# A change to a kernel

A Trainium2 kernel in raw Bass. Each change is traced through the code before it is run; then its result is given, and at the end why.

## The inputs

From the reference program:

~~~python
D_MODEL = 1024
BATCH = 1
SEQ = 256
DEPTH = 2
GRID_W = 64
CTX_LEN = 256
HEAD_DIM = 64
Q_BLOCK = 128
ROPE_THETA = 10000.0
EPS = 1e-6
M_INIT = -1e30
M_HEADS = 4
M_HEAD_DIM = 128
M_WIDTH = M_HEADS * M_HEAD_DIM
M_CHUNK = 128
CONV_K = 3
G_HEADS = 8
G_KV_HEADS = 2
W_HEADS = 8
W_KV_HEADS = 2
WINDOW = 128
N_HEADS = 8
NB_ROWS = 8
NB_COLS = 16
N_BRANCH = 4
BRANCH_WIDTH = 512
N_EXPERTS = 32
N_GROUPS = 4
EXPERTS_PER_GROUP = N_EXPERTS // N_GROUPS
TOP_K = 2
D_EXPERT = 512
MOE_BLOCK = 128
PROJ_WIDTHS = (M_WIDTH, M_WIDTH, M_WIDTH, M_WIDTH, 4 * M_HEADS,
               G_HEADS * HEAD_DIM, G_KV_HEADS * HEAD_DIM, G_KV_HEADS * HEAD_DIM,
               W_HEADS * HEAD_DIM, W_KV_HEADS * HEAD_DIM, W_KV_HEADS * HEAD_DIM,
               N_HEADS * HEAD_DIM, N_HEADS * HEAD_DIM, N_HEADS * HEAD_DIM,
               N_BRANCH * D_MODEL)
N_PROJ = sum(PROJ_WIDTHS)
kernel_name = 'hybrid_mlstm_gqa_swa_natten_moe_dit_block'
_drawn_inputs = setup_inputs
def setup_inputs(seed: int = 0) -> dict:
    key = jax.random.key(seed)
    ks = jax.random.split(key, 32)
    f32 = jnp.float32
    L, D = DEPTH, D_MODEL
    def nrm(k, shape, scale):
        return jax.random.normal(k, shape, f32) * scale
    gate_base = jnp.array([-1.0, 3.0], f32).reshape(1, 1, 2, 1)
    return {
        'x': nrm(ks[0], (BATCH, SEQ, D), 1.0),
        'c': nrm(ks[1], (BATCH, D), 1.0),
        'ctx': nrm(ks[2], (BATCH, CTX_LEN, D), 1.0),
        'c_ctx': nrm(ks[3], (D,), 1.0),
        'w_mod': nrm(ks[4], (L, D, 6 * D), 0.5 * D ** -0.5),
        'b_mod': nrm(ks[5], (L, 6 * D), 0.02),
        'norm1_g': 1.0 + nrm(ks[6], (L, D), 0.05),
        'norm2_g': 1.0 + nrm(ks[7], (L, D), 0.05),
        'w_in': nrm(ks[8], (L, D, N_PROJ), D ** -0.5),
        'm_conv_w': nrm(ks[9], (L, CONV_K, 2 * M_WIDTH), CONV_K ** -0.5),
        'm_conv_b': nrm(ks[10], (L, 2 * M_WIDTH), 0.02),
        'm_gate_b': gate_base + nrm(ks[11], (L, 2, 2, M_HEADS), 0.2),
        'm_norm_g': 1.0 + nrm(ks[12], (L, M_WIDTH), 0.05),
        'g_qnorm': 1.0 + nrm(ks[13], (L, HEAD_DIM), 0.05),
        'g_knorm': 1.0 + nrm(ks[14], (L, HEAD_DIM), 0.05),
        'w_sink': nrm(ks[15], (L, W_HEADS), 0.5),
        'n_rel_bias': nrm(ks[16], (L, N_HEADS, 2 * NB_ROWS - 1, 2 * NB_COLS - 1), 0.5),
        'w_branch': nrm(ks[17], (L, N_BRANCH, BRANCH_WIDTH, D), BRANCH_WIDTH ** -0.5),
        'w_out': nrm(ks[18], (L, D, D), D ** -0.5),
        'w_router': nrm(ks[19], (D, N_EXPERTS), D ** -0.5),
        'router_bias': nrm(ks[20], (N_EXPERTS,), 0.01),
        'e_gate': nrm(ks[21], (L, N_EXPERTS, D, D_EXPERT), D ** -0.5),
        'e_up': nrm(ks[22], (L, N_EXPERTS, D, D_EXPERT), D ** -0.5),
        'e_down': nrm(ks[23], (L, N_EXPERTS, D_EXPERT, D), D_EXPERT ** -0.5),
        'final_g': 1.0 + nrm(ks[24], (D,), 0.05),
    }
def setup_inputs(seed=0):
    import zlib
    import numpy as np
    out = dict(_drawn_inputs(seed))
    spreads = {}
    factors = {'m_conv_b': 12.215,
     'g_qnorm': 3.029,
     'g_knorm': 2.696,
     'w_sink': 30.399,
     'n_rel_bias': 3.141}
    for name, (base, spread) in spreads.items():
        noise = np.random.default_rng([zlib.crc32(name.encode()), seed]).standard_normal(out[name].shape)
        drawn = base * np.exp(spread * noise) if base else spread * noise
        out[name] = __import__('jax').numpy.asarray(drawn.astype(out[name].dtype))
    for name, factor in factors.items():
        out[name] = (out[name] * factor).astype(out[name].dtype)
    return out
~~~

## The kernel

This version passes the check below. Parts that the changes do not touch are left out, as marked.

~~~python
from contextlib import ExitStack
import numpy as np
import concourse.bass as bass
from concourse import mybir
F32 = mybir.dt.float32
I32 = mybir.dt.int32
U32 = mybir.dt.uint32
ALU = mybir.AluOpType
ACT = mybir.ActivationFunctionType
AX = mybir.AxisListType
P = 128
D = 1024
# ... lines 13 to 20 left out
KT_D = D // P
# ... lines 22 to 196 left out
def hybrid_moe_kernel(nc, ins, out):
# ... lines 198 to 200 left out
    with ctx:
# ... lines 202 to 210 left out
        craw = sb("craw", [P, 2, KT_D])
        csil = sb("csil", [P, 2, KT_D])
# ... lines 213 to 300 left out
        ss = small[:, 0:4]
# ... lines 302 to 317 left out
        ready_table = sb("ready_table", [P, 1])
# ... lines 319 to 332 left out
        c_loaded = sem("c_loaded")
        x_tile = [sem(f"x_tile{t}") for t in range(4)]
        x_var = sem("x_var")
        x_std = sem("x_std")
# ... lines 337 to 349 left out
        csil_ready = sem("csil_ready")
# ... lines 351 to 360 left out
        var_ready = sem("var_ready")
# ... lines 362 to 571 left out
        def _(sp):
            sp.dma_start(craw[:, 0, :], ins["c"]).then_inc(c_loaded, 16)
            sp.dma_start(craw[:, 1, :], ins["c_ctx"]).then_inc(c_loaded, 16)
            for l in range(L):
                for at, (dst, src, wait, arrived) in enumerate(blocks[l]):
# ... lines 577 to 582 left out
                    if (l, at) == (0, 3):
                        for t in range(4):
                            for h, name in enumerate(("x", "ctx")):
                                sp.dma_start(X[h * HALF:h * HALF + HALF, t, :],
                                             ins[name][0, t * HALF:t * HALF + HALF, :]).then_inc(x_tile[t], 16)
# ... lines 588 to 773 left out
                        put(2 * i + j, j)
                fetch(EXPERTS - 1, 1)
                for e in range(EXPERTS - 4, EXPERTS):
                    put(e, e % 2)
                step.n = base + EXPERTS - 4
                pool.wait_ge(cnt_ready, l + 1)
                most = pool.value_load(cnt_i[0:1, l, EXPERTS:EXPERTS + 1], min_val=0, max_val=TOK)
                for j in range(2):
                    pool.wait_ge(ys_stored[j], stored_before(l + 1))
                def fetch_outputs(rows_):
                    if l < L - 1:
                        for t in range(4):
                            for k in range(2):
                                at = dest_i[:, l, 4 * k + t:4 * k + t + 1].bitcast(U32)
                                dst = (XE, YS)[k][:, t, :] if t < 2 else YG[:, 2 * (t - 2) + k, :]
                                pool.indirect_dma_start(dst, None, rows_, bass.IndirectOffsetOnAxis(at, 0)).then_inc(yg_full[t], 16)
                        return
                    pool.wait_ge(both_halves, 1)
                    for u in range(2):
                        for k in range(2):
                            at = dest2[:, 2 * k + u:2 * k + u + 1].bitcast(U32)
                            pool.indirect_dma_start((XE, YS)[k][:, u, :], None, rows_,
                                                    bass.IndirectOffsetOnAxis(at, 0)).then_inc(yg_full[u], 16)
                pool.wait_ge(dest_ready, l + 1)
                with pool.If(most > cap):
                    pool.wait_ge(slots_cleared, 16 * sum(N_BLK))
                    for k in range(2):
                        for t in range(4):
                            pool.indirect_dma_start(
                                slot_dram[l], bass.IndirectOffsetOnAxis(dest_i[0:PN, l, 4 * k + t:4 * k + t + 1].bitcast(U32), 0),
                                tokid[0:PN, 4 * l + t:4 * l + t + 1], None).then_inc(slots_written[l], 16)
                    pool.wait_ge(slots_written[l], 128)
                    pool.memset(XE[:, 0, :], 0.0).then_inc(ov_zero[l], 1)
                    pool.wait_ge(ov_zero[l], 1)
                    n_rows = (N_BLK[l] - 1) * cap * EXPERTS // P
                    pool.dma_start(ys_dram[l][cap * EXPERTS:, :].rearrange("(a p) d -> p a d", p=P),
                                   XE[:, 0:1, :].to_broadcast([P, n_rows, D])).then_inc(ov_cleared[l], 16)
                    pool.wait_ge(ov_cleared[l], 16)
                    with pool.Fori(1, N_BLK[l]) as b:
                        with pool.Fori(0, EXPERTS) as e:
                            have = pool.value_load(cnt_i[0:1, l, bass.ds(e, 1)], min_val=0, max_val=TOK)
                            with pool.If(have > b * cap):
                                n = pool.snap(n_ov, min_val=0, max_val=4096)
                                row = b * (cap * EXPERTS) + e
                                slots = slot_dram[l].rearrange("(r e) o -> r (e o)", e=EXPERTS)
                                pool.dma_start(idx[0:cap, 0:1], slots[bass.ds(b * cap, cap), bass.ds(e, 1)],
                                               allow_slow_non_contiguous=True).then_inc(ovi, 16)
                                wait_alone(pool, (ovi, 16 * n + 16))
                                pool.indirect_dma_start(XE[0:cap, 0, :], None, h2_dram[l],
                                                        bass.IndirectOffsetOnAxis(idx[0:cap, 0:1].bitcast(U32), 0),
                                                        bounds_check=4 * PN - 1, oob_is_err=False).then_inc(ovx, 16)
                                for c, w in enumerate(("e_gate", "e_up", "e_down")):
                                    if c == 2:
                                        wait_alone(pool, (ov_g, n + 1))
                                    dst = (OVA, OVB, OVA)[c].rearrange("p (k n) -> p k n", k=8 if c < 2 else 4)
                                    order = "a (p k) n -> p (a k) n" if c < 2 or TILED[l] else "a (k p) n -> p (a k) n"
                                    src = ins[w][l, bass.ds(e, 1)].rearrange(order, p=P)
                                    pool.dma_start(dst, src).then_inc(ov_w[c], 16)
                                wait_alone(pool, (ov_yd, n + 1))
                                ysv = ys_dram[l].rearrange("(r e) d -> r e d", e=EXPERTS)
                                for hf in range(2):
                                    part = YS[0:cap, 0:1, hf * 512:hf * 512 + 512]
                                    pool.dma_start(ysv[bass.ds(b * cap, cap), bass.ds(e, 1), hf * 512:hf * 512 + 512],
                                                   part).then_inc(ov_st, 16)
                                pool.wait_ge(ov_st, 32 * n + 32)
                                pool.reg_add(n_ov, n_ov, 1)
                    fetch_outputs(ys_dram[l])
                with pool.Else():
                    fetch_outputs(ys_dram[l][0:cap * EXPERTS, :])
        @block.scalar
        def _(act):
            step = Steps(act, act_step)
            n_ov = act.alloc_register("act_overflows")
            act.reg_mov(n_ov, 0)
            def evac(g, dst, src, func=ACT.Copy, scale=1.0):
                bank = dense_wait(act, g)
                act.activation(dst, src(bank), func, scale=scale).then_inc(dense_free[g % N_DENSE], 1)
            def scale_first(l, t):
                y0, _, w0, _ = fetched(l, t)
                act.wait_ge(yg_full[t], 32 * (l + 1))
# ... lines 854 to 859 stand in the diff
                NQ = qt * P
                def part_evac(n):
                    evac(G[l, "mod_p", n], PART[n % 2], lambda b: b[:, :])
                def mod_evac(n):
                    at = 512 * MOD_ORDER[n]
                    evac(G[l, "mod_a", n], MODA[:, at:at + 512], lambda b: b[:, :])
                def square(t):
# ... lines 867 to 872 stand in the diff
                part_evac(2)
                if l:
                    scale_first(l - 1, 0)
                mod_evac(1)
# ... lines 877 to 885 stand in the diff
                    scale_first(l - 1, 3)
                    square(1)
                    square(2)
                    square(3)
# ... lines 890 to 901 stand in the diff
                        dst = HT[:, 4 * hf:4 * hf + 4, :].rearrange("p k (s t c) -> p k s t c", s=2, t=4)[:, :, :, t, :]
                        evac(G[l, "ht", 2 * t + hf], dst,
                             lambda b: b[:, :].rearrange("p (k s c) -> p k s c", k=4, s=2))
                for n, (T_, cols) in enumerate([(QT[:, j, 0:NQ], j) for j in range(4)] + [(KT[:, j, :], j) for j in range(4)]):
                    act.wait_ge(conv_ready, 8 * l + n + 1)
                    act.activation(T_, T_, ACT.Silu).then_inc(act_evac, 1)
                evac(G[l, "mif_parts", 0], IF_PARTS, lambda b: b[:, :])
                for t in range(4):
                    evac(G[l, "mv", t], V[:, t, :], lambda b: b[:, :])
                if l == 0:
                    act.wait_ge(par_loaded, N_PAR)
                act.wait_ge(fabs_ready, l + 1)
                step(act.activation(fe, fabs, ACT.Exp, scale=-1.0))
                act.activation(fe, fe, ACT.Ln, bias=1.0).then_inc(fln_ready, 1)
                def pt_evac(a, w):
                    act.wait_ge(pt_full, a + 1)
                    dst = A_PT[:, a % 2, :]
                    if a >= 2:
                        act.wait_ge(o_full, a - 1)
                    act.activation(dst[:, 0:w], ps[6 + a % 2][:, 0:w], ACT.Copy).then_inc(pt_ready[a % 2], 1)
                for t in range(qt):
                    evac(G[l, "mo", t], SGO[:, t, :], lambda b: b[:, :], ACT.Tanh, scale=0.5)
                def spread_evac(h):
                    if h >= 2:
                        act.wait_ge(cb_used, MH * l + h - 1)
                    for d in range(2):
                        g = G[l, "cb", 2 * h + d]
                        evac(g, CBS[:, h % 2, d, :], lambda b: b[:, :])
                        act.wait_ge(dense_free[g % N_DENSE], (g // N_DENSE + 1))
                    act.sem_inc(cb_ready, 1)
                def out_transposed(b):
                    for t in range(qt):
                        evac(G[l, "ot" + b, t], OT[b][:, :, t * P:t * P + P],
                             lambda b_: b_[:, :].rearrange("p (k c) -> p k c", k=4))
                def operands_transposed(b):
                    for t in range(qt):
                        evac(G[l, "qt" + b, t], SET[b]["QT"][:, :, t * P:t * P + P],
                             lambda b_: b_[:, :].rearrange("p (k c) -> p k c", k=4))
                    evac(G[l, "kt" + b, 0], SET[b]["KT1"], lambda b_: b_[:, :])
                def fill(b, i):
                    for k in due(l, b, i):
                        name, j = fill_groups(l, b)[k]
                        g = G[l, name, j]
                        if name[:4] == "gate":
                            if b != "A":
                                act.wait_ge(mg_done, 32 * l + 8 * (STAGES.index(b) - 1) + j + 1)
                            evac(g, SG[:, j, 0:NQ], lambda b_: b_[:, 0:NQ], ACT.Tanh, scale=0.5)
                        elif name == "nq":
                            evac(g, SET["D"]["QT"][:, j, 0:NQ], lambda b_: b_[:, 0:NQ])
                        elif name == "nk":
                            evac(g, SET["D"]["KT"][:, j, :], lambda b_: b_[:, :])
                        elif name == "nv":
                            evac(g, SET["D"]["V"][:, j, :], lambda b_: b_[:, :])
                        elif name in ("gq", "wq"):
                            evac(g, SET["BC"[name == "wq"]]["QN"][j].rearrange("p (j s c) -> p j s c", j=4, s=2),
                                 lambda b_: b_[:, :].rearrange("p (s j c) -> p j s c", s=2, j=4))
                        elif name in ("gkv", "wkv"):
                            evac(g, SET["BC"[name == "wkv"]]["KV"][:, j, :], lambda b_: b_[:, 0:256])
                a0, todo = ITEMS[l, "A"]
                spread_evac(0)
                for i in range(stage_steps(l, "A")):
                    if i < len(todo):
                        h, q = todo[i]
                        lat = q < 2
                        own = 0 if lat else 256
                        act.wait_ge(mx_ready, a0 + i + 1)
                        for d in range(2):
                            act.activation(DW[:, i % 2, d, own:own + 256], DW[:, i % 2, d, own:own + 256], ACT.Exp,
                                           bias=mx[:, i % 2, d, 3:4])
                            if lat:
                                act.activation(DW[:, i % 2, d, 256:512], CBS[:, h % 2, d, 256:512], ACT.Exp,
                                               bias=mx[:, i % 2, d, 3:4])
                            last = act.activation(guard[:, i % 2, d:d + 1], bb[:, q, 4 * d + h:4 * d + h + 1], ACT.Exp,
                                                  bias=mx[:, i % 2, d, 3:4], scale=-1.0)
                        last.then_inc(w_ready, 1)
                    if 1 <= i <= len(todo):
                        pt_evac(a0 + i - 1, 512 if todo[i - 1][1] < 2 else 256)
                    if i < len(todo) and spread_head(l, i) is not None:
                        spread_evac(spread_head(l, i))
                    if i == stage_steps(l, "A") - 1:
                        act.wait_ge(hss_ready, l + 1)
                        act.activation(hss[:, 0:4 * qt], hss[:, 0:4 * qt], ACT.Sqrt).then_inc(hstd_ready, 1)
                    fill("A", i)
                def attention(b, sqrt_at=None):
# ... lines 986 to 994 left out
                    def exponentials(i):
# ... lines 996 to 1001 left out
                        for hf in range(2):
                            last = act.activation(PB[:, hf, 0:512 - lo], SP_[:, hf, lo:512], ACT.Exp, bias=nms[:, at + hf:at + hf + 1],
                                                  scale=0.125, accum_out=rsum[:, at + hf:at + hf + 1])
                        last.then_inc(pair_exp, 1)
                    for i in range(n + 1):
# ... lines 1007 to 1010 left out
                        if i == sqrt_at:
                            act.wait_ge(bss_ready, l + 1)
                            act.activation(bss, bss, ACT.Sqrt).then_inc(bstd_ready, 1)
# ... lines 1014 to 1021 left out
                def deviation(t):
                    n = 4 * l + t + 1
                    act.wait_ge(x_mid, n)
                    act.activation(H2[0:PN, t, :], X[0:PN, t, :], ACT.Square,
                                   accum_out=ss[0:PN, t:t + 1]).then_inc(h2_sum_ready, 1)
                    act.wait_ge(h2_var_ready, n)
                    act.activation(ss[0:PN, t:t + 1], ss[0:PN, t:t + 1], ACT.Sqrt).then_inc(h2_std_ready, 1)
# ... lines 1029 to 1043 left out
                act.activation(ready_table[:, :], ones[:, 0:1], ACT.Sigmoid)
# ... lines 1045 to 1075 left out
            for u in range(2):
                act.wait_ge(x_done, 4 * (L - 1) + u + 1)
                act.activation(HTOK[:, u, :], X[:, u, :], ACT.Square, accum_out=ss[:, u:u + 1]).then_inc(ss_ready, 1)
                act.wait_ge(var_ready, L + u + 1)
                act.activation(ss[:, u:u + 1], ss[:, u:u + 1], ACT.Sqrt).then_inc(std_ready, 1)
        @block.tensor
        def _(pe):
            emitted = [0]
            def dense(g, mms):
                assert g == emitted[0], (g, emitted)
                emitted[0] += 1
                if g >= N_DENSE:
                    pe.wait_ge(dense_free[g % N_DENSE], g // N_DENSE)
                bank = ps[g % N_DENSE]
                ins_ = mms(bank)
                ins_.then_inc(dense_full, 1)
            def project_features(l, name, w, tiles, cols):
                for j in tiles:
                    def mms(bank):
                        for k in range(KT_D):
                            m = pe.matmul(bank[:, 0:cols], w[:, k, j * P:j * P + P], HT[:, k, 0:cols],
                                          start=k == 0, stop=k == KT_D - 1)
                        return m
                    dense(G[l, name, j], mms)
            def project_tokens(l, name, w, tiles, width):
                for t in tiles:
                    def mms(bank):
                        for k in range(KT_D):
                            m = pe.matmul(bank[:, 0:width], HT[:, k, t * P:t * P + P], w[:, k, 0:width],
                                          start=k == 0, stop=k == KT_D - 1)
                        return m
                    dense(G[l, name, t], mms)
            def keep_clock(n):
                for _ in range(n):
                    pe.matmul(ps[7][:, :], ident, consts[:, 0:512], start=True, stop=True)
            n_ov = pe.alloc_register("pe_overflows")
            pe.reg_mov(n_ov, 0)
            for l in range(L):
                PN = rows(l)
                qt = q_tiles(l)
                NQ = qt * P
                def modulation_sum(b, j):
                    pe.wait_ge(acc_ready, sum_index(l, b, j) + 1)
                    both = l < L - 1
                    def mms(bank):
                        for s in range(2):
                            at = s * HALF if both else 0
                            m = pe.matmul(bank[at:at + HALF, :], ones[:, 0:HALF], ACC[:, s, :],
                                          start=both or s == 0, stop=both or s == 1)
                        return m
                    dense(G[l, "sum" + b, j], mms)
                def modulation_parts(j):
                    pe.wait_ge(cs_ready, l + 1)
                    w = weights(pe, (l, "mod", j))
                    def mms(bank):
                        for k in range(KT_D):
                            t = 32 * (k % 4)
                            m = pe.matmul(bank[t:t + 32, :], CS[:, k, :], w[:, k, :], start=k < 4, stop=k >= 4)
                        return m
                    dense(G[l, "mod_p", j], mms)
                def modulation_row(j):
                    parts = G[l, "mod_p", j]
                    pe.wait_ge(pick_loaded, 16 * (l + 1))
                    pe.wait_ge(dense_free[parts % N_DENSE], parts // N_DENSE + 1)
                    def mms(bank):
                        pe.matmul(bank[:, :], PICK, PART[j % 2], start=True, stop=False)
                        if l:
                            pe.wait_ge(next_loaded, 32 * l)
                        else:
                            pe.wait_ge(mod_loaded, 32)
                        at = 512 * MOD_ORDER[j]
                        return pe.matmul(bank[:, :], one_row[:, :], MODA[0:1, at:at + 512], start=False, stop=True)
                    dense(G[l, "mod_a", j], mms)
                def transposes(g, srcs, pn=P):
                    def mms(bank):
                        for k, s in enumerate(srcs):
                            m = pe.transpose(bank[:, k * pn:k * pn + pn], s, ident[0:pn, 0:pn])
                        return m
                    dense(g, mms)
                modulation_parts(0)
                for n in range(4):
                    if n < 3:
                        modulation_parts(n + 1)
# ... lines 1159 to 1165 stand in the diff
                        transposes(G[l, "ht", 2 * t + hf], [HTOK[:, t, (4 * hf + k) * P:(4 * hf + k + 1) * P] for k in range(4)])
                    if l == 0 and t < 3:
                        keep_clock(1)
                def evacuated(last):
                    for g in range(last - N_DENSE + 1, last + 1):
                        pe.wait_ge(dense_free[g % N_DENSE], g // N_DENSE + 1)
                evacuated(G[l, "ht", 7])
                project_features(l, "mq", weights(pe, (l, "mq")), range(4), NQ)
                project_features(l, "mk", weights(pe, (l, "mk")), range(4), TOK)
                if l == 0:
                    pe.wait_ge(par_loaded, N_PAR)
                def gate_parts(bank):
                    for k in range(KT_D):
                        at = 32 * (k % 4)
                        m = pe.matmul(bank[at:at + 32, :], w_if[:, k, :, :].rearrange("p l c -> p (l c)"), HT[:, k, :], start=k < 4, stop=k >= 4)
                    return m
                dense(G[l, "mif_parts", 0], gate_parts)
                project_tokens(l, "mv", weights(pe, (l, "mv")), range(4), 512)
                parts = G[l, "mif_parts", 0]
                pe.wait_ge(dense_free[parts % N_DENSE], parts // N_DENSE + 1)
                def gate_rows(bank):
                    for t in range(4):
                        m = pe.matmul(bank[:, t * 16:t * 16 + 16], IF_PARTS[:, t * P:t * P + P], const("fold")[:, 16 * l:16 * l + 16],
                                      start=True, stop=True)
                    return m
                dense(G[l, "mif", 0], gate_rows)
                project_tokens(l, "mo", weights(pe, (l, "mo")), range(qt), 512)
                pe.wait_ge(lf_ready, l + 1)
                def running_sums(bank):
                    rows_ = bank[:, 0:32].rearrange("p (t c) -> p t c", t=4)
                    pe.matmul(rows_[:, :, 0:4], const("from_here"), lf[:, :, 0:4], start=True, stop=False)
                    pe.matmul(rows_[:, :, 4:8], const("up_to_here"), lf[:, :, 4:8], start=False, stop=False)
                    for s in (2, 3):
                        pe.matmul(rows_[:, 0:2, :], ones, lf[:, s:s + 1, :].to_broadcast([P, 2, 8]), start=False, stop=False)
                    for t, s, d in ((3, 2, 0), (1, 0, 0), (2, 3, 1), (0, 1, 1)):
                        m = pe.matmul(rows_[:, t, 4 * d:4 * d + 4], ones, lf[:, s, 4 * d:4 * d + 4], start=False, stop=t == 0)
                    return m
                dense(G[l, "cum", 0], running_sums)
                def spread(h):
                    for d in range(2):
                        def mms(bank):
                            for s in range(4):
                                m = pe.matmul(bank[:, s * P:s * P + P],
                                              cc[:, s, 4 * d + h:4 * d + h + 1].to_broadcast([P, P]), ident,
                                              start=True, stop=True)
                            return m
                        dense(G[l, "cb", 2 * h + d], mms)
                def out_transposed(b):
                    pe.wait_ge(o_ready, 4 * l + STAGES.index(b) + 1)
                    for t in range(qt):
                        transposes(G[l, "ot" + b, t], [O[:, t, k * P:k * P + P] for k in range(4)])
                def operands_transposed(b):
                    pe.wait_ge(rot_ready, 2 * l + "BC".index(b) + 1)
                    for t in range(qt):
                        transposes(G[l, "qt" + b, t], [SET[b]["QN"][t][:, k * P:k * P + P] for k in range(4)])
                    transposes(G[l, "kt" + b, 0], [SET[b]["KV"][:, t, 0:P] for t in range(4)])
                def gate(b, ft):
                    w = weights(pe, (l, "gate" + b, ft // 4))
                    def mms(bank):
                        for k in range(KT_D):
                            m = pe.matmul(bank[:, 0:NQ], w[:, k, (ft % 4) * P:(ft % 4) * P + P], HT[:, k, 0:NQ],
                                          start=k == 0, stop=k == KT_D - 1)
                        return m
                    dense(G[l, "gate" + b, ft], mms)
                def value(b, ft):
                    if ft == 0 and b == "A":
                        evacuated(G[l, "otA", qt - 1])
                    elif ft == 0:
                        pe.wait_ge(o_ready, 4 * l + STAGES.index(b) + 1)
                    wb = weights(pe, (l, "val" + b))
                    def mms(bank):
                        for k in range(4):
                            m = pe.matmul(bank[:, 0:NQ], wb[:, k, ft * P:ft * P + P], OT[b][:, k, 0:NQ],
                                          start=k == 0, stop=k == 3)
                        return m
                    dense(G[l, "val" + b, ft], mms)
                def fill(b, groups):
                    for k in groups:
                        name, j = fill_groups(l, b)[k]
                        if name[:4] == "gate":
# ... lines 1246 to 1411 left out
                keep_clock(4)
# ... lines 1413 to 1417 left out
                keep_clock(8)
# ... lines 1419 to 1441 left out
                keep_clock(4)
# ... lines 1443 to 1563 left out
                most = pe.value_load(cnt_i[0:1, l, EXPERTS:EXPERTS + 1], min_val=0, max_val=TOK)
                with pe.If(most > cap):
                    pe.wait_ge(y_done, eb + EXPERTS + 1)
                    with pe.Fori(1, N_BLK[l]) as b:
                        with pe.Fori(0, EXPERTS) as e:
                            have = pe.value_load(cnt_i[0:1, l, bass.ds(e, 1)], min_val=0, max_val=TOK)
                            with pe.If(have > b * cap):
                                n = pe.snap(n_ov, min_val=0, max_val=4096)
                                wait_alone(pe, (ovx, 16 * n + 16))
                                turn_tokens(0, cap).then_inc(ov_xt, 1)
                                pe.wait_ge(ov_xtr, n + 1)
                                pe.wait_ge(ov_w[0], 16 * n + 16)
                                hidden(2, OVA.rearrange("p (k n) -> p k n", k=8)).then_inc(ov_g, 1)
                                pe.wait_ge(ov_w[1], 16 * n + 16)
                                hidden(3, OVB.rearrange("p (k n) -> p k n", k=8)).then_inc(ov_u, 1)
                                pe.wait_ge(ov_w[2], 16 * n + 16)
                                pe.wait_ge(ov_hid, n + 1)
                                w = OVA.rearrange("p (k n) -> p k n", k=4)
                                if TILED[l]:
                                    turn_hidden(0).then_inc(ov_ht, 1)
                                    wait_alone(pe, (ov_htr, n + 1))
                                    down_tiled(w).then_inc(ov_y, 2)
                                else:
                                    pe.sem_inc(ov_ht, 1)
                                    down(0, w, 0).then_inc(ov_y, 1)
                                    down(1, w, 0).then_inc(ov_y, 1)
                                pe.wait_ge(ov_yd, n + 1)
                                pe.reg_add(n_ov, n_ov, 1)
        @block.vector
        def _(dve):
            step = Steps(dve, dve_step)
            n_ov = dve.alloc_register("dve_overflows")
            dve.reg_mov(n_ov, 0)
            def free(g, ins_):
                ins_.then_inc(dense_free[g % N_DENSE], 1)
            def free_step(g, ins_):
                ins_.then_inc(dense_free[g % N_DENSE], 1)
                dve.wait_ge(dense_free[g % N_DENSE], g // N_DENSE + 1)
            sum_ops = [0]
            dve.wait_ge(csil_ready, 1)
            def spread_c():
                for s in range(2):
                    dst = CS[:, :, s * 16:s * 16 + 16]
                    last = dve.tensor_copy(dst, csil[:, s, :].unsqueeze(2).to_broadcast([P, KT_D, 16]))
                step(last)
                dve.memset(one_row[:, :], 1.0).then_inc(cs_ready, 1)
            def add_output(l, t):
                y0, y1, *w = fetched(l, t)
                dve.wait_ge(yg_full[t], 32 * (l + 1))
                dve.wait_ge(y_scaled, 4 * l + t + 1)
                step(dve.scalar_tensor_tensor(out=y0, in0=y1, scalar=w[1], in1=y0, op0=ALU.mult, op1=ALU.add))
                dve.tensor_tensor(y0, y0, GA2[:, :], ALU.mult).then_inc(yg_used, 1)
                dve.wait_ge(yg_used, 4 * l + t + 1)
                dve.tensor_tensor(X[:, t, :], X[:, t, :], y0, ALU.add).then_inc(x_done, 1)
                dve.wait_ge(x_done, 4 * l + t + 1)
            for l in range(L):
                PN = rows(l)
                qt = q_tiles(l)
                NQ = qt * P
                def modulated(dst, pn, t, scale, shift, done):
                    step(dve.scalar_tensor_tensor(out=dst[0:pn, t, :], in0=X[0:pn, t, :], scalar=rstd[0:pn, t:t + 1],
                                                  in1=scale[0:pn, :], op0=ALU.mult, op1=ALU.mult))
                    dve.tensor_tensor(dst[0:pn, t, :], dst[0:pn, t, :], shift[0:pn, :], ALU.add).then_inc(done, 1)
                def mod_arrived(n):
                    g = G[l, "mod_a", n]
                    dve.wait_ge(dense_free[g % N_DENSE], g // N_DENSE + 1)
                if l == 0:
                    spread_c()
                    dve.wait_ge(mod_loaded, 32)
                else:
                    for t in range(4):
                        add_output(l - 1, t)
                    dve.wait_ge(next_loaded, 32 * l)
                mod_arrived(0)
                mod_arrived(1)
                step(dve.scalar_tensor_tensor(out=MODA[:, D:2 * D], in0=MODA[:, D:2 * D], scalar=1.0, in1=G1,
                                              op0=ALU.add, op1=ALU.mult))
                def add_shift(t):
                    dve.tensor_tensor(HTOK[:, t, :], HTOK[:, t, :], MODA[:, 0:D], ALU.add).then_inc(h_ready, 1)
                def add_scale(t):
# ... lines 1644 to 1658 stand in the diff
                    dve.tensor_scalar(ss[:, :], ss[:, :], 1.0 / D, EPS, ALU.mult, ALU.add).then_inc(var_ready, 1)
                    dve.wait_ge(std_ready, l + 1)
                    step(dve.reciprocal(rstd[:, :], ss[:, :]))
                    for t in range(4):
                        last = add_scale(t)
                    step(last)
                    mod_arrived(2)
                    mod_arrived(3)
                    for t in range(4):
                        add_shift(t)
                if l == 0:
                    dve.wait_ge(consts_loaded, 16)
                    dve.wait_ge(par_loaded, N_PAR)
                    step(dve.tensor_scalar(nsink[:, :, :], sink[:, :, :], -1.0, None, ALU.mult))
                for n in range(8):
                    T_ = (QT if n < 4 else KT)[:, n % 4, :]
                    segs = 2 if (n >= 4 or NQ == TOK) else 1
                    g = G[l, "mq" if n < 4 else "mk", n % 4]
                    bank = dense_wait(dve, g)
                    w3 = segs * 256
                    def seg(ap, a, b_):
                        return ap[:, 0:w3].rearrange("p (s c) -> p s c", s=segs)[:, :, a:b_]
                    if n == 0:
                        dve.wait_ge(h_ready, 4 * l + 4)
                    step(dve.tensor_scalar(T_[:, 0:w3], bank[:, 0:w3], conv_w[:, l, 1, n:n + 1], conv_b[:, l, n:n + 1],
                                           ALU.mult, ALU.add))
                    step(dve.scalar_tensor_tensor(out=seg(T_, 1, 256), in0=seg(bank, 0, 255), scalar=conv_w[:, l, 0, n:n + 1],
                                                  in1=seg(T_, 1, 256), op0=ALU.mult, op1=ALU.add))
                    free_step(g, dve.scalar_tensor_tensor(out=seg(T_, 0, 255), in0=seg(bank, 1, 256),
                                                          scalar=conv_w[:, l, 2, n:n + 1], in1=seg(T_, 0, 255),
                                                          op0=ALU.mult, op1=ALU.add))
                    dve.sem_inc(conv_ready, 1)
                g = G[l, "mif", 0]
                bank = dense_wait(dve, g)
                free_step(g, dve.tensor_tensor(ifb[:, :, :], bank[:, 0:64].rearrange("p (t c) -> p t c", t=4),
                                               gate_b[:, l, :].unsqueeze(1).to_broadcast([P, 4, 16]), ALU.add))
                gv = ifb[:, :, :].rearrange("p t (d g h) -> p t d g h", d=2, g=2)
                step(dve.tensor_copy(fx.rearrange("p t (d h) -> p t d h", d=2), gv[:, :, :, 1, :]))
                dve.scalar_tensor_tensor(out=fabs, in0=fx, scalar=-1.0, in1=fx, op0=ALU.mult, op1=ALU.max).then_inc(fabs_ready, 1)
                dve.wait_ge(fln_ready, l + 1)
                dve.scalar_tensor_tensor(out=lf, in0=fx, scalar=0.0, in1=fe, op0=ALU.min, op1=ALU.subtract).then_inc(lf_ready, 1)
                g = G[l, "cum", 0]
                bank = dense_wait(dve, g)
                sums = bank[:, 0:32].rearrange("p (t c) -> p t c", t=4)
                step(dve.tensor_copy(bb[:, :, :], sums))
                free_step(g, dve.tensor_tensor(cc[:, :, :].rearrange("p t (d h) -> p t d h", d=2), gv[:, :, :, 0, :],
                                               sums.rearrange("p t (d h) -> p t d h", d=2), ALU.subtract))
                dve.sem_inc(cc_ready, 1)
                def o_evac(a, dst):
                    dve.wait_ge(o_full, a + 1)
                    dve.tensor_copy(dst, ps[3][:, 0:MD]).then_inc(o_done, 1)
                a0, todo = ITEMS[l, "A"]
                w_base = sum(len(ITEMS[m, "A"][1]) for m in range(l))
                def decay(i):
                    h, q = todo[i]
                    own = 0 if q < 2 else 256
                    if q == 0:
                        dve.wait_ge(cb_ready, MH * l + h + 1)
                    for d in range(2):
                        strip = const(("fwd", "bwd")[d])
                        at = P - (q % 2) * P
                        w_, m_ = DW[:, i % 2, d, :], mx[:, i % 2, d, :]
                        step(dve.tensor_tensor(w_[:, own:own + 256], CBS[:, h % 2, d, own:own + 256],
                                               strip[:, at:at + 256], ALU.add))
                        dve.tensor_reduce(m_[:, 0:1], w_[:, own:own + 256], AX.X, ALU.max)
                        src = CBS[:, h % 2, d, 256:512] if q < 2 else w_[:, 256:512]
                        step(dve.tensor_reduce(m_[:, 1:2], src, AX.X, ALU.max))
                        dve.tensor_reduce(m_[:, 3:4], m_[:, 0:2], AX.X, ALU.max, negate=True).then_inc(
                            mx_ready if d else dve_half, 1)
                    if q == qt - 1:
                        dve.sem_inc(cb_used, 1)
                def weigh(i):
                    h, q = todo[i]
                    a = a0 + i
                    lo = 0 if q < 2 else 256
                    dve.wait_ge(s_full, a + 1)
                    dve.wait_ge(w_ready, w_base + i + 1)
                    w_ = DW[:, i % 2, :, :]
                    for d in range(2):
                        step(dve.scalar_tensor_tensor(out=w_[:, d, lo:512], in0=ps[4 + a % 2][:, lo:512], scalar=MD ** -0.5,
# ... lines 1739 to 1799 left out
                def accumulate(b, j, ops):
                    at = sum_index(l, b, j)
                    both = l < L - 1
                    for k, part in ops:
# ... lines 1804 to 1809 left out
                        c = csil[:, part if both else 0, (k if both else 2 * k + part):(k if both else 2 * k + part) + 1]
# ... lines 1811 to 2010 left out
                def second_norm(t):
                    n = 4 * l + t + 1
                    dve.wait_ge(h2_sum_ready, n)
                    dve.tensor_scalar(ss[0:PN, t:t + 1], ss[0:PN, t:t + 1], 1.0 / D, EPS, ALU.mult, ALU.add).then_inc(h2_var_ready, 1)
                    dve.wait_ge(h2_std_ready, n)
                    step(dve.reciprocal(rstd[0:PN, t:t + 1], ss[0:PN, t:t + 1]))
# ... lines 2017 to 2203 left out
            def final(u):
                dve.wait_ge(ss_ready, 4 * L + u + 1)
                dve.tensor_scalar(ss[:, u:u + 1], ss[:, u:u + 1], 1.0 / D, EPS, ALU.mult, ALU.add).then_inc(var_ready, 1)
                dve.wait_ge(std_ready, L + u + 1)
                step(dve.reciprocal(rstd[:, u:u + 1], ss[:, u:u + 1]))
# ... lines 2209 to 2243 left out
~~~

## The check

Each version is built for the chip and then run in the instruction-level simulator with its race detector on. The run must end, and the outputs must be finite and agree with the reference within bounds. A version can fail by a data race, a semaphore race, a deadlock, NaN or inf, wrong values, a read of memory that it has not written, or a refusal by the build. The simulator fills memory that was never written with NaN and refuses most reads of bytes that still belong to an earlier tile.

## Change 1, to the kernel above

~~~diff
--- before.py
+++ after.py
@@ -854,6 +854,7 @@
                 act.activation(y0, y0, ACT.Copy, scale=w0).then_inc(y_scaled, 1)
             act.wait_ge(c_loaded, 32)
             act.activation(csil[:, :, :], craw[:, :, :], ACT.Silu).then_inc(csil_ready, 1)
+            act.activation(ready_table[:, :], craw[:, 0, 0:1], ACT.Sqrt, scale=0.0)
             for l in range(L):
                 PN = rows(l)
                 qt = q_tiles(l)
@@ -867,6 +868,12 @@
                     if l:
                         act.wait_ge(x_done, 4 * (l - 1) + t + 1)
                     act.activation(HTOK[:, t, :], X[:, t, :], ACT.Square, accum_out=ss[:, t:t + 1]).then_inc(ss_ready, 1)
+                def first_square(t):
+                    act.wait_ge(x_tile[t], 32)
+                    square(t)
+                def first_root(t):
+                    act.wait_ge(x_var, t + 1)
+                    act.activation(ss[:, t:t + 1], ss[:, t:t + 1], ACT.Sqrt).then_inc(x_std, 1)
                 part_evac(0)
                 part_evac(1)
                 mod_evac(0)
@@ -877,9 +884,14 @@
                 part_evac(3)
                 if l:
                     scale_first(l - 1, 1)
+                else:
+                    first_square(0)
                 mod_evac(2)
                 if l:
                     scale_first(l - 1, 2)
+                else:
+                    first_root(0)
+                    first_square(1)
                 mod_evac(3)
                 if l:
                     square(0)
@@ -890,12 +902,10 @@
                     act.wait_ge(var_ready, l + 1)
                     act.activation(ss[:, :], ss[:, :], ACT.Sqrt).then_inc(std_ready, 1)
                 else:
-                    for t in range(4):
-                        act.wait_ge(x_tile[t], 32)
-                        square(t)
-                        act.wait_ge(x_var, t + 1)
-                        act.activation(ss[:, t:t + 1], ss[:, t:t + 1], ACT.Sqrt).then_inc(x_std, 1)
-                    act.wait_ge(var_ready, 1)
+                    first_root(1)
+                    for t in (2, 3):
+                        first_square(t)
+                        first_root(t)
                     act.sem_inc(std_ready, 1)
                 for t in range(4):
                     for hf in range(2):
@@ -1159,7 +1169,7 @@
                     modulation_row(n)
                 if l == 0:
                     pe.wait_ge(consts_loaded, 16)
-                keep_clock(16 if l else 6)
+                keep_clock(16 if l else 1)
                 for t in range(4):
                     pe.wait_ge(h_ready, 4 * l + t + 1)
                     for hf in range(2):
@@ -1644,15 +1654,26 @@
                     return dve.scalar_tensor_tensor(out=HTOK[:, t, :], in0=X[:, t, :], scalar=rstd[:, t:t + 1],
                                                     in1=MODA[:, D:2 * D], op0=ALU.mult, op1=ALU.mult)
                 if l == 0:
-                    mod_arrived(2)
-                    mod_arrived(3)
-                    for t in range(4):
+                    def variance(t):
                         dve.wait_ge(ss_ready, t + 1)
                         dve.tensor_scalar(ss[:, t:t + 1], ss[:, t:t + 1], 1.0 / D, EPS, ALU.mult, ALU.add).then_inc(x_var, 1)
+                    def scaled(t):
                         dve.wait_ge(x_std, t + 1)
                         step(dve.reciprocal(rstd[:, t:t + 1], ss[:, t:t + 1]))
                         step(add_scale(t))
-                        add_shift(t)
+                    for t in range(2):
+                        variance(t)
+                        scaled(t)
+                    mod_arrived(2)
+                    mod_arrived(3)
+                    add_shift(0)
+                    variance(2)
+                    add_shift(1)
+                    scaled(2)
+                    variance(3)
+                    add_shift(2)
+                    scaled(3)
+                    add_shift(3)
                     dve.sem_inc(var_ready, 1)
                 else:
                     dve.wait_ge(ss_ready, 4 * (l + 1))
~~~

### Trace

1. The diff, hunk by hunk.
   - ACT prologue: a new `Sqrt` reads `craw[:, 0, 0:1]` at scale 0.0 and writes `ready_table`.
   - ACT: new helpers `first_square(t)` (`x_tile`, `X`, `HTOK`, `ss`, `ss_ready`) and `first_root(t)` (`x_var`, `ss`, `x_std`).
   - ACT, l = 0: square 0 goes between part_evac(3) and mod_evac(2); root 0 and square 1 go between mod_evac(2) and mod_evac(3).
   - ACT tail: root 1, then square and root for tiles 2 and 3. `act.wait_ge(var_ready, 1)` goes; `sem_inc(std_ready, 1)` stays.
   - PE: `keep_clock` drops from 6 to 1 at l = 0 (PSUM `ps[7]`).
   - DVE, l = 0: variance, scale and shift are interleaved, with tiles 0 and 1 scaled before `mod_arrived(2)` and `(3)`.

2. New prologue `Sqrt`. Is its input written? `act.wait_ge(c_loaded, 32)` stands above it, and both DMAs into `craw` add 16 each, so 32 means both landed. The result is sqrt(0·c + 0) = 0, since `c` is finite; no NaN. Input and output are [128, 1] SBUF fp32, which ACT may read and write. `ready_table` has its own `sb` allocation of [P, 1]. Its later printed writer is `act.activation(ready_table[:, :], ones[:, 0:1], ACT.Sigmoid)` on the same engine. The Trainium skill's PSUM page calls the ScalarE queue strict FIFO. Between the two writes ACT also waits on DVE and PE work that depends on later ACT completions: `first_root(0)` waits for `x_var`, which follows `ss_ready` from a later ACT instruction. No printed line reads the value. Nothing fails here.

3. ACT against DVE by hand, l = 0. ACT runs p0, p1, a0, p2, a1, p3, square 0, a2, root 0, square 1, a3, root 1, square 2, root 2, square 3, root 3. DVE runs arrived 0 and 1, the G1 step, variance 0, scaled 0, variance 1, scaled 1, arrived 2 and 3, shift 0, variance 2, shift 1, scaled 2, variance 3, shift 2, scaled 3, shift 3.
   - variance 0 waits `ss_ready` 1, from square 0, which waits for nothing from DVE.
   - root 0 waits `x_var` 1. DVE needs only a0 and a1 for that, both evacuated earlier on ACT.
   - scaled 0 waits `x_std` 1, from root 0. variance 1 waits `ss_ready` 2, from square 1, just after root 0.
   - root 1 waits `x_var` 2, from variance 1, which does not need a3. scaled 1 waits `x_std` 2, from root 1.
   - `mod_arrived(2)` and `(3)` come after that; a2 and a3 precede root 1 on ACT, so both waits are reachable.
   - variance 2 waits `ss_ready` 3; root 2 waits `x_var` 3; scaled 2 waits `x_std` 3. For tile 3 the three values are 4.
   No cycle appears.

4. PE inside that chain. Its groups come in order p0, p1, a0, p2, a1, p3, a2, a3, the order in which ACT evacuates them. Row a2 waits only for PART slot 0's evacuation (p2) and loads; a3 waits for p3, evacuated before square 0. Neither needs DVE beyond `cs_ready`, which `spread_c()` raises first.

5. Could `first_square(0)` hold ACT for ever on `x_tile[0]`? SP issues the X loads at `(l, at) == (0, 3)`, two of 16 each per tile, giving 32. If the wait of block 3, in left-out lines, needed evacuation a2, a cycle would form. The `blocks` list is left out. Block 3 would most naturally be the fourth modulation weight, whose group p3 is evacuated before square 0; a printed dependency on a2 does not exist. No failure is shown.

6. `ss` column t: square writes it, DVE reads and rewrites it after `ss_ready` t+1, ACT takes the root after `x_var` t+1, DVE inverts it after `x_std` t+1. Each handover is a completion increment by one producer. While root 0 works, only column 0 is touched; square 1 touches column 1. `variance(2)` works on column 2 while `add_shift(1)` works on HTOK and MODA.

7. `HTOK` tile t: square's scratch write completes before `ss_ready`, so `add_scale(t)` follows it. The step wrapper covers `add_scale(t)` before any later `add_shift(t)`. Shifts still run 0, 1, 2, 3, so `h_ready` = t+1 still means tile t. PE waits `h_ready` t+1 before transposing tile t.

8. Is MODA ready for the earlier scales? `add_scale` reads `MODA[:, D:2 * D]`; the G1 instruction already read and wrote that whole half after only `mod_arrived(0)` and `mod_arrived(1)`, and it is stepped. DVE reads the shift half `MODA[:, 0:D]` only after arrivals 2 and 3. ACT's a2 and a3 writes are to the other chunks, so they do not meet the early scale reads. `MOD_ORDER` itself is unprinted, but the old G1 placement requires that split.

9. The removed `var_ready` wait. It kept ACT behind DVE's l = 0 tail. ACT's next writes are HT evacuations, each behind a PE transpose that waited for `h_ready`; root 3's `x_var` 4 also places DVE past its earlier tiles. ACT next writes `ss` in `deviation`, behind `x_mid`; the producing line is left out, but that DVE work stands later in its stream. At l = 1 ACT waits `var_ready` 2: one from `dve.sem_inc(var_ready, 1)`, one from the layer 1 `tensor_scalar`; both are required, so no early pass. DVE waits `std_ready` 2 at l = 1: ACT's plain increment plus the root's. The first comes earlier now, but the threshold still needs the second. The finals count 3 and 4 unchanged.

10. `keep_clock(1)` removes five dummy matmuls into `ps[7]` with no increments attached. `consts_loaded` is still waited for before it. No count changes.

11. Does HTOK share bytes with PART, PICK or anything that PE still reads for a2 and a3? Square 0 now overlaps a2 and square 1 overlaps a3; formerly both followed all four evacuations. The HTOK, PART and PICK declarations are left out. No printed line shows an alias, so this stays a residual risk.

12. Arithmetic per tile is the same: square sum, scale by 1/D plus EPS, root, reciprocal, scale, shift. Only order moved.

13. Forecast: a pass. The riskiest new access is the early `HTOK` and `ss` write of squares 0 and 1 beside the last modulation rows. `ss_ready`, `x_var` and `x_std` close it against DVE; against PE it rests on separate buffers, which is unseen. A hidden overlap would show as a data race.

Verdict before the run: it passes the check (chance of passing: 84 in 100).

### Result

The version passed the check. It also gave the right result on a Trainium2 chip.

## Why change 1 passed

A near version failed with a data race:

~~~text
RaceCondition: Single-core race (core 0)
READ(csil) without proper synchronization with prior op WRITE(csil) which is Activation instruction #1, but this READ is only synchronized with Activation instructions through #0.
Prior Instruction I-1168 : ACT Activation wait:S[c_loaded]>=32 out=[dt.float32@csil_set:[[16, 128], [1, 16]]] in=[dt.float32@craw_set:[[16, 128], [1, 16]], 0, 1, 0] func=ActivationFunctionType.Silu  update:S[csil_ready]++1
Current Instruction I-1169 : ACT Activation out=[dt.float32@ready_table_set:[[1, 128], [1, 1]]] in=[dt.float32@csil_set:[[16, 128], [1, 1]], 0, 1, 0] func=ActivationFunctionType.Sqrt 
~~~

From that version to this one:

~~~diff
--- before.py
+++ after.py
@@ -855,5 +855,5 @@
             act.wait_ge(c_loaded, 32)
             act.activation(csil[:, :, :], craw[:, :, :], ACT.Silu).then_inc(csil_ready, 1)
-            act.activation(ready_table[:, :], csil[:, 0, 0:1], ACT.Sqrt)
+            act.activation(ready_table[:, :], craw[:, 0, 0:1], ACT.Sqrt, scale=0.0)
             for l in range(L):
                 PN = rows(l)
~~~

The easiest place to break is the added `Sqrt`, directly behind the `Silu` that writes `csil`. The near version read `csil[:, 0, 0:1]`. Its message reports exactly that: I-1169 reads `csil`, but is synchronized with Activation instructions only through #0, while the write is #1, I-1168. The increment of `csil_ready` existed, but ACT did not wait for it.

This version reads `craw[:, 0, 0:1]`. The SP DMAs write those bytes, and `act.wait_ge(c_loaded, 32)` stands in front; two DMAs of 16 each make 32. `Silu` only reads `craw`, so nothing is left unordered. `scale=0.0` separately makes the argument zero whatever the sign of `c`.

The deciding rule comes from the message: place in the ACT queue does not order a read after the previous instruction's write. The Trainium skill's VectorE page agrees, reporting a stale ScalarE accumulator output used as the next instruction's `scale`.

The moved norm work obeys the same rule. Each root reads `ss` after `act.wait_ge(x_var, t + 1)`; that increment follows DVE's `dve.wait_ge(ss_ready, t + 1)`, so the square's accumulator write is complete. DVE inverts only after `x_std`. Scales of tiles 0 and 1 need the G1 half of `MODA`, while every shift stays behind `mod_arrived(2)` and `mod_arrived(3)`.

The trace in hindsight. Step 2 decided the added instruction by naming `act.wait_ge(c_loaded, 32)`, and steps 3 and 6 the reordered handshake. Step 2 did not say why an input from the `Silu` just above would be unsafe.

Step 4 does not name that `dense` can also wait on `dense_free[g % N_DENSE]` for its bank. Step 9 is false in "root 3's `x_var` 4 also places DVE past its earlier tiles": `variance(3)` raises it before `add_shift(2)`.

Steps 5, 8, 9 and 11 rested partly on left-out lines: `blocks`, `MOD_ORDER`, the producer of `x_mid`, and the HTOK, PART and PICK declarations. The pass settles, for the simulator, that no deadlock or race arises there; the separate chip run gave the right result.

To carry over. When a table-warming activation is added right behind another ACT instruction, check that its input is not that instruction's output unless a completion wait stands between; an input already covered by its DMA wait, here `craw` behind `c_loaded`, is ordered.
